# A change to a kernel

A Trainium2 kernel in raw Bass. Each change is traced through the code before it is run; then its result is given, and at the end why.

## The inputs

From the reference program:

~~~python
D_MODEL = 1024
BATCH = 1
SEQ = 512
DEPTH = 2
GRID_W = 64
CTX_LEN = 256
N_MIXERS = 2
N_A_LAYERS = (DEPTH + 1) // 2
N_B_LAYERS = DEPTH // 2
CHUNK = 64
EPS = 1e-6
N_MOD = 6
A_HEADS = 8
A_DK = D_MODEL // 16
A_DV = D_MODEL // 8
A_PROJ = 2 * A_HEADS * A_DK + 2 * A_HEADS * A_DV + 4 * A_HEADS
CONV_W = 5
B_HEADS = 8
B_DK = D_MODEL // B_HEADS
B_DV = D_MODEL // B_HEADS
B_PROJ = 2 * B_HEADS * B_DK + 2 * B_HEADS * B_DV
ROPE_BASE = 10000.0
N_EXPERTS = 16
EXPERT_FF = D_MODEL
CAPACITY_FACTOR = 2
DEPTH_2 = 1
MIX_WIDTH = D_MODEL
DA_HEADS = 4
DA_QK_DIM = 64
DA_V_DIM = 2 * DA_QK_DIM
DA_WIDTH = DA_HEADS * DA_V_DIM
GLA_HEADS = 4
GLA_V_DIM = 64
GLA_K_DIM = GLA_V_DIM // 2
GLA_WIDTH = GLA_HEADS * GLA_V_DIM
GLA_GATE_RANK = 16
GLA_GATE_NORM = 16.0
GLA_CHUNK = 64
POOL_WINDOWS = (2, 4, 8, 16)
POOL_GROUPS = 4
POOL_WIDTH = MIX_WIDTH - DA_WIDTH - GLA_WIDTH
POOL_GROUP_DIM = POOL_WIDTH // POOL_GROUPS
DA_Q_COLS = DA_HEADS * 2 * DA_QK_DIM
DA_V_COLS = DA_WIDTH
def setup_inputs(seed=0):
    out = dict(first_inputs(seed))
    for name, value in second_inputs(seed + 1).items():
        if name != "x":
            out[name + "_2"] = value
    return out
def setup_inputs(seed=0):
    import zlib
    import numpy as np
    out = dict(_drawn_inputs(seed))
    spreads = {}
    factors = {'norm_mix_g': 4.553,
     'norm_ffn_g': 4.888,
     'mlstm_conv_b': 8.0,
     'mlstm_igate_b': 8.0,
     'mlstm_head_norm_g': 5.833,
     'ret_group_norm_g': 8.0,
     'lambda_vecs_2': 5.166,
     'gla_gate_b_2': 5.596}
    for name, (base, spread) in spreads.items():
        noise = np.random.default_rng([zlib.crc32(name.encode()), seed]).standard_normal(out[name].shape)
        drawn = base * np.exp(spread * noise) if base else spread * noise
        out[name] = jnp.asarray(drawn.astype(out[name].dtype))
    for name, factor in factors.items():
        out[name] = (out[name] * factor).astype(out[name].dtype)
    return out
~~~

## The kernel

This version passes the check below. Parts that the changes do not touch are left out, as marked.

~~~python
from contextlib import ExitStack
import numpy as np
import concourse.bass as bass
from concourse import mybir
F32 = mybir.dt.float32
U32 = mybir.dt.uint32
ACT = mybir.ActivationFunctionType
ALU = mybir.AluOpType
AX_X = mybir.AxisListType.X
P = 128
D = 1024
KT = D // P
LAT, CTX = 512, 256
# ... lines 14 to 22 left out
EXPERTS = 16
CAP_LAT, CAP_CTX = 2 * LAT // EXPERTS, 2 * CTX // EXPERTS
GROUP = 32
# ... lines 26 to 65 left out
    def __init__(self, eng, sem, at=0):
        self.eng, self.sem, self.at = eng, sem, at
# ... lines 68 to 79 left out
        self.mod = sb("mod", [P, DEPTH, 2, N_MOD * KT, 1])
# ... lines 81 to 87 left out
        at = VEC_AT[name]
        return self.vec[:, at:at + n, 0]
def square_sums(ctx, nc, K, name, parts, ready, sq=None, pairs=False):
    if sq is None:
        sq = ctx.enter_context(nc.sbuf_tensor(f"{name}_sq", [P, 2, TOK], F32))
    def squares(act, sig, c=None):
        if pairs:
            which = [u for u in ((2 * c - 2, 2 * c - 1) if c < len(parts) // 2 - 1 else range(2 * c - 2, 2 * c + 2)) if u >= 0]
        else:
            which = range(len(parts))
        for u in which:
            k, a, b = parts[u]
            ready(act, sig, u)
            if u >= 2:
                act.wait_ge(sig["sq_summed"], u - 1)
            act.activation(sq[:, u % 2, a:b], K.x[:, k, a:b], ACT.Square).then_inc(sig["sq_squared"], 1)
    def sums(pool, sig):
        step = Steps(pool, sig["sq_summed"])
# ... lines 106 to 116 left out
        self.first = [0]
        for w, _, _ in layers:
# ... lines 119 to 123 left out
        self.sig = Signals(nc, name)
        self.landed = [self.sig[f"landed_{s}"] for s in range(self.SLOTS)]
        self.at = 0
        self.asked = 0
    def place(self, g):
        layer = max(n for n in range(len(self.layers)) if self.first[n] <= g)
        return layer, g - self.first[layer]
# ... lines 131 to 133 left out
        _, kt, cols = self.layers[self.at]
# ... lines 135 to 143 left out
    def wait(self, eng, c):
        g = self.first[self.at] + c
        eng.wait_ge(self.landed[g % self.SLOTS], 16 * (g // self.SLOTS + 1))
# ... lines 147 to 154 left out
        self.K, self.dram, self.sig, self.parts = K, dram, sig, parts
        self.w = sb("ada_w", [P, KT, D])
        self.row = sb("ada_row", [P, D // 4])
        self.ps, self.ps_t = pb("ada_ps", [P, 512]), pb("ada_pst", [P, 512])
    def products(self, pe, n, landed):
        sig = self.sig
# ... lines 161 to 175 left out
        sig, K = self.sig, self.K
        layer, part = self.parts[n]
        dve.wait_ge(sig["ada_turned"], n + 1)
        turned = self.ps_t[:, 0:2 * P].rearrange("p (b c r) -> p c b r", b=2, c=4)
        at = VEC_AT["ada_b"] + layer * 48 + part * KT
# ... lines 181 to 195 left out
    def __init__(self, nc, ctx, K, dram, sig, name, parts, room=None, rooms=None):
        sb = lambda n, s: ctx.enter_context(nc.sbuf_tensor(f"{name}_{n}", s, F32))
        self.K, self.dram, self.sig, self.parts = K, dram, sig, parts
        self.rooms = rooms or [(sb("ada_w", [P, 2, D])[:] if room is None else room).rearrange("p q (c n) -> p q c n", c=4)]
        self.row = sb("ada_row", [P, D // 4])
        self.bank = bank = ctx.enter_context(nc.psum_tensor(f"{name}_ada_ps", [P, 512], F32))
        self.ps, self.ps_t = bank[:, 0:256], bank[:, 256:512]
# ... lines 203 to 206 left out
        layer, part = self.parts[m // self.PIECES]
# ... lines 208 to 211 left out
        sig = self.sig
# ... lines 213 to 234 left out
        self.K, self.dram, self.sig, self.rooms = K, dram, Signals(nc, "late"), (sixth, last)
# ... lines 236 to 242 left out
        self.row, self.ps, self.ps_t = row, bank[:, 0:256], bank[:, 256:512]
    def tensor(self, pe):
        sig = self.sig
# ... lines 246 to 258 left out
        dve.tensor_copy(self.row[:], self.ps).then_inc(self.sig["row"], 1)
    def finish(self, dve):
        K = self.K
        dve.wait_ge(self.sig["turned"], 1)
        turned = self.ps_t.rearrange("p (b c r) -> p c b r", b=2, c=4)
# ... lines 264 to 267 left out
def first_stage(nc, K, dram, prefetch):
    sig = Signals(nc, "first")
    with ExitStack() as ctx:
        mods = Modulations(nc, ctx, K, dram, sig, "mod0", [(0, 1)])
        ps_q = ctx.enter_context(nc.psum_tensor("first_psq", [P, 1024], F32))
        ps_c = ctx.enter_context(nc.psum_tensor("first_psc", [P, 512], F32))
# ... lines 274 to 328 left out
def seven(nc, K, dram, name, feed, rhs, sums, evacuate, make=True, by_token=False, mods=(), room=None, on_scalar=None,
          after=None, beside=None, limit=None, norm=None):
    _, kt, cols = feed.layers[feed.at]
    pair = by_token or cols == P
    half, hk = rhs.shape[2] // 2, kt // 2
    width = cols if pair else cols // 2
    groups = feed.chunks() // (2 if pair else 1)
    per = half // P if by_token else 1
    items = [(g, t) for g in range(groups) for t in range(per)]
    N = width if by_token else half
    sig = Signals(nc, name)
# ... lines 340 to 355 left out
    with ExitStack() as ctx:
        S = ctx.enter_context(nc.sbuf_tensor(f"{name}_s", [P, 2, 3, hk, width], F32))
        keep = ctx.enter_context(nc.sbuf_tensor(f"{name}_keep", [P, 4, N], F32))
        first, fifth, U, V = (keep[:, n] for n in range(4))
        ps = ctx.enter_context(nc.psum_tensor(f"{name}_ps", [P, 7, 512], F32))
        side = SideModulations(nc, ctx, K, dram, sig, name, mods, room) if mods else None
        bank = lambda c, n: ps[:, 6 if n == 3 else 3 * (c % 2) + n, 0:N]
# ... lines 363 to 532 left out
    for room, n, half in rooms:
# ... lines 534 to 554 left out
    def __init__(self, K, segments, gain, shift, given=False, late=None):
        self.K, self.segments, self.gain, self.shift, self.given, self.late = K, segments, gain, shift, given, late
        self.tiles = segments[-1][1] // P
    def begin(self, nc, ctx, sig, name, ps, columns):
        self.sig, self.ps, self.columns = sig, ps, columns
# ... lines 560 to 562 left out
    def wait(self, eng, k):
        eng.wait_ge(self.sig["normed"], k + 1)
    def tensor(self, pe):
        K, sig = self.K, self.sig
# ... lines 567 to 577 left out
        K, sig = self.K, self.sig
# ... lines 579 to 593 left out
        K, sig, n = self.K, self.sig, self.tiles
# ... lines 595 to 614 left out
        self.K, self.once = K, once
    def begin(self, nc, ctx, sig, name, ps, columns):
        self.sig, self.ps = sig, ps
# ... lines 618 to 620 left out
    def wait(self, eng, k):
        eng.wait_ge(self.sig["normed"], k + 1)
# ... lines 623 to 628 left out
        K, sig = self.K, self.sig
# ... lines 630 to 634 left out
        K, sig = self.K, self.sig
# ... lines 636 to 651 left out
def modulated_norm(K, layer, part, segments, given=False, late=None):
    return Norm(K, segments, lambda r, k: K.gain[:, layer, part, r, k, :],
                lambda r, k: K.mod[:, layer, r, 3 * part * KT + k, :], given, late)
def sums_beside(ctx, nc, K, name, width):
    squares, sums = square_sums(ctx, nc, K, name, [(k, 0, width) for k in range(KT)],
                                lambda eng, sig, u: eng.wait_ge(sig["c12" if u % 2 == 0 else "c21"], u // 2 + 1), pairs=True)
    return {"scalar": squares, "gpsimd": sums}
def add_gated(K, layer, part):
    def evacuate(dve, step, n, a, b, psum, extra):
        cuts = [a] + [LAT] * (a < LAT < b) + [b]
        for a0, b0 in zip(cuts, cuts[1:]):
            gate = K.mod[:, layer, int(a0 >= LAT), (3 * part + 2) * KT + n, :]
            xv = K.x[:, n, a0:b0]
# ... lines 665 to 681 left out
GATE, UP, DOWN = 0, 1, 2
def route(nc, K, dram, layer, nt, streams, router, router_landed, sorting, sorting_landed, ids, shift_rows, first_gather,
# ... lines 684 to 686 left out
    sig = Signals(nc, name)
    with ExitStack() as ctx:
# ... lines 689 to 696 left out
        R = first_row[-1]
        G = sum(n for _, n in copies) // 2
# ... lines 699 to 702 left out
        place = sb("place", [R, 2 * 8])
# ... lines 704 to 712 left out
        turned = [ps[:, 0:G * EXPERTS].rearrange("p (g e) -> p g e", e=EXPERTS) for ps in (ps_l, ps_c)]
        offsets = ps_l[:, 96:96 + EXPERTS * len(streams)].rearrange("p (r e) -> p r e", e=EXPERTS)
        columns = ps_c[:, 0:nt]
# ... lines 716 to 721 left out
        units = [(tt, half) for tt in range(nt) for half in range(2)]
        with nc.Block(no_gpsimd_drain=True) as block:
# ... lines 724 to 731 left out
            def _(pe):
# ... lines 733 to 754 left out
                def turn_h(u):
                    tt, half = units[u]
                    pe.wait_ge(sig["gained"], 4 * half + 4)
# ... lines 758 to 771 left out
                for r in range(len(streams)):
                    for k in range(KT):
                        q, half = k // 2, k % 2
# ... lines 775 to 777 left out
                for n in range(2):
# ... lines 779 to 781 left out
                    mm.then_inc(sig["turned"], 1)
# ... lines 783 to 806 left out
            def _(pool):
                pool.wait_ge(sig["h_stored"], 16 * nt)
                pool.wait_ge(sig["ids"], len(streams))
                first_gather(pool)
            @block.vector
            def _(dve):
# ... lines 813 to 821 left out
                dve.tensor_copy(offset[:, 0:len(streams)], offset_ps).then_inc(sig["offset_out"], 1)
# ... lines 823 to 861 left out
                dve.tensor_tensor(lists[:, 0], spread(place), mine, ALU.mult).then_inc(sig["lists"], 1)
                dve.tensor_tensor(lists[:, 1], spread(best), mine, ALU.mult).then_inc(sig["lists"], 1)
                dve.wait_ge(sig["turned"], 1)
# ... lines 865 to 869 left out
                dve.tensor_copy(ids["place"][:, :, :, 0], turned[0])
                dve.wait_ge(sig["turned"], 2)
# ... lines 872 to 874 left out
    parts, at = [], 0
# ... lines 876 to 879 left out
class Experts:
    BESIDE = (((), (0, 1, 2), (3, 4, 11), (5, 6, 12)), ((0, 1, 2, 3, 4, 5, 6, 18), (10,), (11,), (12,)))
    def __init__(self, nc, K, dram, layer, room, slots):
        self.layer, self.room, self.SLOTS, self.dram = layer, room, slots, dram
        self.sig = Signals(nc, f"moe{layer}")
# ... lines 885 to 899 left out
        self.first_chunk = {what: 4 * n for n, what in enumerate(order)}
# ... lines 901 to 903 left out
    def home(self, n):
        at = self.slot(n)
        return self.homes[at] if at < self.SLOTS else self.guests[at - self.SLOTS]
    def wait(self, pe, n):
        pe.wait_ge(self.landed[self.slot(n)], 16 if n < self.AHEAD else 16 * ((n - self.AHEAD) // self.SLOTS + 2))
# ... lines 909 to 926 left out
def experts_stage(nc, K, dram, layer, segments, W):
    nt = LT if len(segments) == 1 else TT
    both = nt == TT
    ns = CAP_LAT + (CAP_CTX if both else 0)
    G = ns // GROUP
    name = f"moe{layer}"
    streams = [(0, LT, 0, CAP_LAT)] + ([(LT, TT, CAP_LAT, ns)] if both else [])
    h_rows = dram[f"h_rows{layer}"]
    QUARTER = D // 4
    LAST, LATE = EXPERTS - 1, EXPERTS - 2
    first_chunk = W.first_chunk
    used_up = lambda e, part: first_chunk[e, part] + 4
    with ExitStack() as ctx:
# ... lines 940 to 942 left out
        place = sb("place", [P, G, EXPERTS, 1])
        for n in range(len(W.homes), W.SLOTS):
            W.homes.append(sb(f"slot_{n}", [P, 2, D])[:])
        sig = W.sig
# ... lines 947 to 960 left out
        with ExitStack() as sub:
            sbs = lambda n, s: sub.enter_context(nc.sbuf_tensor(f"{name}_{n}", s, F32))
            xs = sbs("xs", [P, 2, G, QUARTER])
            silu, hid, hid_t = sbs("silu", [P, G, QUARTER]), sbs("hid", [P, G, QUARTER]), sbs("hid_t", [P, G, QUARTER])
            y = sbs("y", [P, G, QUARTER]) if both else None
            count = sbs("count", [P, LAT])
            alone_y = (tail[:, G * QUARTER:3 * G * QUARTER].rearrange("p (a g n) -> p a g n", a=2, g=G) if both else
                       sbs("alone_y", [P, 2, G, QUARTER]))
            last_y = alone_y[:, LAST % 2]
            onehot = sbs("onehot", [P, 2, G, LAT])
            sq = W.room[:, 0:4 * D].rearrange("p (n t) -> p n t", t=LAT)
# ... lines 972 to 975 left out
            kept_sums = sbs("kept_sums", [P, len(streams) * P])
            acc_tok = K.h[:].rearrange("p k t -> p (k t)")[:, 0:nt * D].rearrange("p (t c) -> p t c", c=D)
            lat_ps = lambda part: ps[:, 2 * part]
            ctx_ps = lambda part: ps[:, 2 * part + 1, 0:QUARTER]
            def group_ps(part, g):
                return ps[:, 2 * part, g * QUARTER:(g + 1) * QUARTER] if g < 2 else ctx_ps(part)
            def product(pe, e, part, chunks=range(4), groups=range(G)):
                for c in chunks:
                    n = first_chunk[e, part] + c
                    W.wait(pe, n)
                    weights = W.home(n)
                    if len(weights.shape) == 3:
                        weights = weights.rearrange("p m (q c) -> p m q c", q=4)
                    for m in range(2):
                        k = 2 * c + m
                        for g in groups:
                            turned = hid_t[:, g] if part == DOWN else xs[:, e % 2, g]
                            for q in range(4):
                                mm = pe.matmul(group_ps(part, g)[32 * q:32 * q + 32], turned[:, k * GROUP:(k + 1) * GROUP],
                                               weights[:, m, q],
                                               start=(k == 0 and g != 1), stop=(k == KT - 1), skip_group_check=True)
# ... lines 997 to 1009 stand in the diff
                    sp.dma_start(count[:], dram["count"]).then_inc(sig["count"], 16)
                    for n in range(W.AHEAD, len(W.source)):
                        last_user = n - W.AHEAD if n < W.AHEAD + W.SLOTS else n - W.SLOTS
                        sp.wait_ge(sig["w_used"], last_user + 1)
                        W.load(sp, n)
                @block.gpsimd
                def _(pool):
                    def add_up(e):
# ... lines 1018 to 1020 left out
                        if e >= 1:
                            pool.wait_ge(sig["added"], 16 * G * e)
                        acc = dram[f"acc{layer}"]
                        for g in range(G):
                            pool.indirect_dma_start(out=acc, out_offset=bass.IndirectOffsetOnAxis(rows_id[:, g, e:e + 1], 0),
                                                    in_=y[:, g], in_offset=None, compute_op=ALU.add).then_inc(sig["added"], 16)
                    for e in range(LAST):
                        pool.wait_ge(sig["xs"], G + e)
                        gather(pool, e + 1)
                        if both and e >= 1:
                            add_up(e - 1)
                @block.tensor
                def _(pe):
                    def add_alone(e, batch):
                        at = ROUND * ALONE.index(e) + batch[0] // 4
                        if at >= 1:
                            pe.wait_ge(sig["alone_summed"], 4 * at)
                        if both:
                            for u in batch:
                                r, dt = units[u]
                                t0, t1, _, _ = streams[r]
                                for tt in range(t0, t1):
# ... lines 1043 to 1074 stand in the diff
                        pe.wait_ge(sig["xs"], g + 1)
                        product(pe, 0, GATE, groups=(g,))
                    for e in range(LAST):
                        if e >= 1:
                            pe.wait_ge(sig["hid"], e)
                        product(pe, e, UP)
                        if not both and e >= 1:
                            pe.wait_ge(sig["onehot"], G * e)
                            pe.wait_ge(sig["y"], e)
                            add_alone(e - 1, batches[0])
                        pe.wait_ge(sig["xs"], G + e + 1)
                        pe.wait_ge(sig["silu"], e + 1)
                        product(pe, e + 1, GATE)
                        if not both and e >= 1:
                            add_alone(e - 1, batches[1])
                        pe.wait_ge(sig["hid_t"], e + 1)
                        if e >= 1:
# ... lines 1092 to 1118 stand in the diff
                    mm.then_inc(sig["sums_turned"], 1)
                @block.scalar
                def _(act):
                    def gate(e):
                        act.wait_ge(sig["w_used"], used_up(e, GATE))
                        if e >= 1:
                            act.wait_ge(sig["hid"], e)
                        ins = act.activation(silu[:, 0:2].rearrange("p g c -> p (g c)"), lat_ps(GATE), ACT.Silu)
                        if both:
                            ins = act.activation(silu[:, 2], ctx_ps(GATE), ACT.Silu)
                        ins.then_inc(sig["silu"], 1)
                    gate(0)
                    for e in range(LAST):
                        gate(e + 1)
                        if not both:
                            act.wait_ge(sig["w_used"], used_up(e, DOWN))
                            act.activation(alone_y[:, e % 2].rearrange("p g c -> p (g c)"), lat_ps(DOWN),
                                           ACT.Copy).then_inc(sig["y"], 1)
                    if both:
# ... lines 1138 to 1153 stand in the diff
                        ins = act.activation(kept_sums[0:rows, r * P:(r + 1) * P], ps[0:rows, 7, r * P:(r + 1) * P], ACT.Copy)
                    ins.then_inc(sig["sums_kept"], 1)
                    act.wait_ge(sig["sums_turned"], 1)
                    act.activation(K.total[:, 0:nt, 0], sums_by_token[:, :, 0], ACT.Sqrt, bias=K.col("eps"),
                                   scale=1.0 / D).then_inc(sig["root"], 1)
                @block.vector
                def _(dve):
                    def fill_onehot(e):
# ... lines 1162 to 1172 stand in the diff
                        if batch[0] == 0 and at:
# ... lines 1174 to 1180 stand in the diff
                    def turn_first():
                        for g in range(G):
                            dve.wait_ge(sig[f"first_rows_{g}"], 16)
                            shift_and_wait(rows[:, g], shift_rows[:, g // 2])
                            dve.transpose(xs[:, 0, g], rows[:, g]).then_inc(sig["xs"], 1)
                    def turn_rows(e):
                        dve.wait_ge(sig["gathered"], 16 * G * e)
                        shift_and_wait(rows[:, 0:2], shift_rows[:, 0:1].to_broadcast([P, 2, QUARTER]))
                        if both:
                            shift_and_wait(rows[:, 2], shift_rows[:, 1])
                        if e >= 2:
                            dve.wait_ge(sig["w_used"], used_up(e - 2, UP))
# ... lines 1193 to 1196 left out
                    if not both:
                        dve.wait_ge(sig["weigh"], 1)
                        dve.tensor_tensor(weigh[:, :, 1], K.cols("final_g", KT), K.cols("final_g", KT),
                                          ALU.mult).then_inc(sig["weigh"], 1)
                    dve.wait_ge(sig["count"], 16)
                    dve.memset(kept_sums[:], 0.0).then_inc(sig["kept_clear"], 1)
                    if both:
                        fill_onehot(LATE)
                        fill_onehot(LAST)
# ... lines 1206 to 1211 stand in the diff
                                                silu[:, 0:2].rearrange("p g c -> p (g c)"), lat_ps(UP), ALU.mult)
                        if both:
                            ins = dve.tensor_tensor(hid[:, 2], silu[:, 2], ctx_ps(UP), ALU.mult)
                        ins.then_inc(sig["hid"], 1)
                        dve.wait_ge(sig["hid"], e + 1)
# ... lines 1217 to 1225 stand in the diff
                            dve.wait_ge(sig["w_used"], used_up(e, DOWN))
                            dve.tensor_copy(alone_y[:, 0, 0:2].rearrange("p g c -> p (g c)"), lat_ps(DOWN))
                            dve.tensor_copy(alone_y[:, 0, 2], ctx_ps(DOWN)).then_inc(sig["y"], 1)
                        elif e < LATE:
                            dve.wait_ge(sig["w_used"], used_up(e, DOWN))
                            if e >= 1:
                                dve.wait_ge(sig["added"], 16 * G * e)
                            for g in range(G):
# ... lines 1234 to 1249 stand in the diff
                    dve.reciprocal(K.total[:, 0:nt, 0], K.total[:, 0:nt, 0])
        sig.release()
ORDER = ([4, 5, 0, 1, 2, 3], [5, 4, 3, 2, 1, 0])
def in_sequence(t, d, seg):
    rows = slice(32 * d, 32 * d + HEADS)
    if d == 0:
        return t[rows, CTX:TOK] if seg == 0 else t[rows, 0:CTX]
    return t[rows, TOK - 1:CTX - 1:-1] if seg == 0 else t[rows, CTX - 1::-1]
def mlstm_gates(nc, ctx, K, dram, w, landed, gate_rows, gate_tok, v, chunks):
    R = 32 + HEADS
    sb = lambda n, s: ctx.enter_context(nc.sbuf_tensor(f"gates_{n}", s, F32))
    E = chunks["E"]
    ig, fg, ya, yb, yc, lf, zero = (E[0:R, n // 2, n % 2] for n in range(7))
    weights = chunks["W"][1][0:R]
    top_in, decay = sb("top_in", [R, TT]), sb("decay", [R, TT])
    ps = ctx.enter_context(nc.psum_tensor("gates_ps", [P, 1024], F32))
    ps_t = ctx.enter_context(nc.psum_tensor("gates_pst", [P, 2, 512], F32))
    turned = [ps_t[:, n, 0:m * TT * R].rearrange("p (u r) -> p u r", r=R) for n, m in ((0, 2), (1, 1))]
# ... lines 1268 to 1276 left out
    def turn(pe, sig):
# ... lines 1278 to 1281 left out
        mm.then_inc(sig["turned"], 1)
# ... lines 1283 to 1290 left out
    def chain(dve, step, sig):
# ... lines 1292 to 1303 left out
        F, g, G = ya, yb, yc
# ... lines 1305 to 1326 left out
    def keep_turned(dve, sig):
        dve.wait_ge(sig["turned"], 1)
        dve.tensor_copy(gate_tok[:, 0:2 * TT], turned[0])
        dve.tensor_copy(gate_tok[:, 2 * TT:3 * TT], turned[1])
    def store(pool, sig):
        pool.wait_ge(sig["m_exp"], 1)
        for d in range(2):
            rows, to = slice(32 * d, 32 * d + HEADS), slice(d * HEADS, (d + 1) * HEADS)
            pool.dma_start(dram["top_scratch"][to], gate_rows[rows, 1]).then_inc(sig["stored"], 16)
            pool.dma_start(dram["weight_scratch"][to], weights[rows, 0]).then_inc(sig["stored"], 16)
# ... lines 1337 to 1347 left out
def mlstm_values(nc, K, dram, feed, qk, v, o, gate_rows, gate_tok, gate_w, gate_w_landed, chunks, o_slots):
    _, kt, cols = feed.layers[feed.at]
    pairs = feed.chunks() * TT // 2
    BUFFERS = 3
    sig = Signals(nc, "v")
# ... lines 1353 to 1357 left out
    with ExitStack() as ctx:
# ... lines 1359 to 1361 left out
        ps = ctx.enter_context(nc.psum_tensor("v_ps", [P, 3, 512], F32))
        product = lambda u: ps[:, u % BUFFERS].rearrange("p (m n) -> p m n", m=2)
        with nc.Block() as block:
            @block.sync
            def _(sp):
# ... lines 1367 to 1375 left out
                sp.wait_ge(sig["turned"], 1)
# ... lines 1377 to 1385 left out
            def _(pe):
                gates["logits"](pe, sig)
                for u in range(pairs):
                    c, m = divmod(2 * u, TT)
                    feed.wait(pe, c)
# ... lines 1391 to 1404 left out
            def _(act):
                gates["exponential"](act, sig)
                for u in range(pairs):
                    c, m = divmod(2 * u, TT)
                    act.wait_ge(sig["pair_done"], u + 1)
                    act.activation(v[:, m:m + 2, 2 * c:2 * c + 2, 0:DV], product(u).rearrange("p m (h c) -> p m h c", h=2),
                                   ACT.Copy).then_inc(sig["psum_free"], 1)
# ... lines 1412 to 1436 left out
def convolve(K, qk, conv, dve, sig, c, before=0):
# ... lines 1438 to 1461 left out
    sig = chunks["sig"]
# ... lines 1463 to 1474 left out
    sig, E = chunks["sig"], chunks["E"]
    act.wait_ge(sig["masked"], h + 1)
    for t in tiles:
        at = slice(t * P, (t + 1) * P)
# ... lines 1479 to 1481 left out
def scale_q(dve, chunks, qk, p):
    sig, W = chunks["sig"], chunks["W"]
# ... lines 1484 to 1487 left out
def mlstm_attention(nc, K, dram, qk, v, o, gate_room, gate_tok, feed, o_slots, chunks):
    sig, E, W, decay = (chunks[n] for n in ("sig", "E", "W", "decay"))
# ... lines 1490 to 1492 left out
    place = [[ORDER[d].index(t) for t in range(TT)] for d in range(2)]
    with ExitStack() as ctx:
        sb = lambda n, s: ctx.enter_context(nc.sbuf_tensor(f"mlstm_{n}", s, F32))
        room = feed.slots[:, 2:4].rearrange("p s n -> p (s n)")
# ... lines 1497 to 1506 left out
        half = lambda h: slice(A_DK * (h % 2), A_DK * (h % 2 + 1))
        unit = lambda h, q: 3 * h + q
# ... lines 1509 to 1520 left out
        with nc.Block() as block:
# ... lines 1522 to 1537 left out
            def _(pe):
# ... lines 1539 to 1571 left out
                def o_piece(u):
# ... lines 1573 to 1579 left out
                    for k in range(4 * part, 4 * part + 4):
                        mm = pe.matmul(ps_g[:, 0:TOK // 2], w[:, k], K.h[:, k, a:a + TOK // 2], start=(k == 0), stop=(k == KT - 1),
                                       skip_group_check=True)
# ... lines 1583 to 1587 left out
                def outs(h, q):
# ... lines 1589 to 1601 left out
                    for b in range(2):
                        t = 2 * q + b
                        for d in range(2):
                            if q < 2 and h + 1 < HEADS and 2 * b + d < 3:
                                score(h + 1, 3 * q + 2 * b + d)
                            if place[d][t]:
                                mm = pe.matmul(out(n)[:, b, d], W[p % 2][half(h), d, tile(t)],
                                               state[half(h), p % 2, d, place[d][t] - 1], start=False, stop=True,
                                               skip_group_check=True)
# ... lines 1611 to 1645 left out
            def _(act):
# ... lines 1647 to 1652 left out
                def squares(h, tiles):
                    act.wait_ge(sig["normed"], unit(h, 3))
                    for t in tiles:
                        if h:
                            act.wait_ge(sig["squared"], TT * (h - 1) + t + 1)
                        act.activation(K.sumsq[:, tile(t)], y[h][:, t], ACT.Square, accum_out=ss[:, h, t:t + 1]
                                       ).then_inc(sig["squared"], 1)
# ... lines 1660 to 1673 left out
                EARLY, LATE, ALL = range(3), range(3, TT), range(TT)
# ... lines 1675 to 1807 left out
MLSTM_ROOMS = (3 * TOK, KT * (TOK + 6), TT * HEADS * (DV + 1), KT * TOK, Feed.SLOTS * KT * CHUNK_COLS)
def mlstm_layer(nc, K, dram, W):
    with ExitStack() as ctx:
# ... lines 1811 to 1824 left out
        with ExitStack() as sub:
            sbs = lambda n, s: sub.enter_context(nc.sbuf_tensor(f"mlstm_{n}", s, F32))
# ... lines 1827 to 1892 left out
        xv = x[:, 4 * u:4 * u + 4, 0:LAT]
# ... lines 1894 to 1926 left out
RETENTION_ROOMS = (HEADS * LAT, TT * D, HEADS * LAT, HEADS * TOK, Feed.SLOTS * KT * CHUNK_COLS)
# ... lines 1928 to 1949 left out
        places, at = [], 0
# ... lines 1951 to 1954 left out
        later, sooner, once, ctx_f, near_x, _, sq, rstd, ctx_x = places
# ... lines 1956 to 1995 left out
        sig = rsig
# ... lines 1997 to 2177 left out
    N, W, NB = LAT // C, GLA_HEADS * GLA_DV, 5 * P
    units = [(h, i) for h in range(H) for i in (range(LT) if h < H - 1 else reversed(range(LT)))]
# ... lines 2180 to 2190 left out
        ps = ctx.enter_context(nc.psum_tensor("hym_ps", [P, 8, 512], F32))
# ... lines 2192 to 2688 left out
    def add(dve, step, n, a, b, psum, extra):
        xv = K.x[:, n, a:b]
        if extra is not None:
            step(dve.tensor_tensor(xv, xv, extra, ALU.add))
        return dve.tensor_tensor(xv, xv, psum, ALU.add)
# ... lines 2694 to 2700 left out
        sig = Signals(nc, "hym")
# ... lines 2702 to 2717 left out
        product = ctx.enter_context(nc.sbuf_tensor("ff_product", [P, 4, LAT // 2], F32))
        first, others = silu_behind(ff, LAT)
# ... lines 2720 to 2745 left out
        K = Kept(nc, ctx)
# ... lines 2747 to 2767 left out
    where = np.where(p[:, None] < 64, (t // 64)[None, :], (t % 64)[None, :]).astype(f)
# ... lines 2769 to 2802 left out
    row = np.arange(96)
# ... lines 2804 to 2824 left out
    two = lambda v: np.concatenate([v.reshape(64, 1)] * 2, 0)
# ... lines 2826 to 2846 left out
    for layer in range(DEPTH):
# ... lines 2848 to 2880 left out
    for layer in range(DEPTH):
# ... lines 2882 to 2891 left out
~~~

## The check

Each version is built for the chip and then run in the instruction-level simulator with its race detector on. The run must end, and the outputs must be finite and agree with the reference within bounds. A version can fail by a data race, a semaphore race, a deadlock, NaN or inf, wrong values, a read of memory that it has not written, or a refusal by the build. The simulator fills memory that was never written with NaN and refuses most reads of bytes that still belong to an earlier tile.

## Change 1, to the kernel above

~~~diff
--- before.py
+++ after.py
@@ -997,13 +997,19 @@
                     if groups[-1] == G - 1:
                         mm.then_inc(sig["w_used"], 1)
             units = [(r, dt) for r in range(len(streams)) for j in range(2) for dt in range(j, KT, 2)]
-            BANKS, DOWN_BANKS = 7, (2 * DOWN, 2 * DOWN + 1)
-            bank = lambda u: (6 + u) % BANKS
+            at_end = [unit for unit in units if unit[0] == 1] + [(0, 4 * half + d) for half in range(2) for d in (1, 3, 0, 2)]
+            end_banks = ((3, 6, 0, 1, 5, 3, 6, 0) + (1, 5, 3, 6, 4, 0, 1, 5)) if both else (0, 1, 3, 5, 6, 4, 0, 1)
+            half_bank = (2 * DOWN, 2 * UP)
+            ctx_units = range(0, len(at_end) - KT)
+            ctx_batches = [ctx_units[b:b + 4] for b in range(0, len(ctx_units), 4)]
+            half_units = [range(len(ctx_units) + 4 * half, len(ctx_units) + 4 * half + 4) for half in range(2)]
             room = lambda u: ((6, 7, 0, 1) if both else (1, 3, 5, 6))[u % 4]
             ALONE = (LATE,) if both else tuple(range(LAST))
             ROUND = len(units) // 4
             batches = [range(b, b + 4) for b in range(0, len(units), 4)]
-            span = lambda u: (streams[units[u][0]][1] - streams[units[u][0]][0]) * P
+            tiles = lambda r: streams[r][1] - streams[r][0]
+            span = lambda u: tiles(units[u][0]) * P
+            end_span = lambda u: tiles(at_end[u][0]) * P
             with nc.Block() as block:
                 @block.sync
                 def _(sp):
@@ -1043,32 +1049,69 @@
                                     pe.matmul(ps[:, room(u), (tt - t0) * P:(tt - t0 + 1) * P],
                                               acc_tok[:, tt, dt * P:(dt + 1) * P], K.ident[:], start=(tt == t0), stop=False,
                                               skip_group_check=True)
-                        spread_result(batch, alone_y[:, e % 2], e % 2, room, not both, "alone_turned")
-                    def spread_result(batch, result, which, place, begin, done):
-                        r = units[batch[0]][0]
-                        groups = range(streams[r][2] // GROUP, streams[r][3] // GROUP)
-                        for g in groups:
-                            for u in batch:
-                                dt = units[u][1]
+                        for g in range(G):
+                            of_g = [u for u in batch if streams[units[u][0]][2] <= g * GROUP < streams[units[u][0]][3]]
+                            for u in of_g:
+                                r, dt = units[u]
                                 quad = slice(32 * (dt // 2), 32 * (dt // 2) + 32)
-                                mm = pe.matmul(ps[:, place(u), 0:span(u)], result[quad, g, (dt % 2) * P:(dt % 2 + 1) * P],
-                                               onehot[quad, which, g, 0:span(u)], start=(begin and g == groups[0]),
-                                               stop=(g == groups[-1]), skip_group_check=True)
-                                if g == groups[-1]:
-                                    mm.then_inc(sig[done], 1)
-                    def add_last(batch):
+                                last = g == streams[r][3] // GROUP - 1
+                                mm = pe.matmul(ps[:, room(u), 0:span(u)], alone_y[quad, e % 2, g, (dt % 2) * P:(dt % 2 + 1) * P],
+                                               onehot[quad, e % 2, g, 0:span(u)], start=(not both and g == 0), stop=last,
+                                               skip_group_check=True)
+                                if last:
+                                    mm.then_inc(sig["alone_turned"], 1)
+                    def last_half(half, chunks):
+                        for c in chunks:
+                            n = first_chunk[LAST, DOWN] + c
+                            W.wait(pe, n)
+                            weights = W.home(n)
+                            if len(weights.shape) == 3:
+                                weights = weights.rearrange("p m (q c) -> p m q c", q=4)
+                            for m in range(2):
+                                k = 2 * c + m
+                                for g in range(2):
+                                    for q in range(2):
+                                        quad = 32 * (2 * g + q)
+                                        mm = pe.matmul(ps[quad:quad + 32, half_bank[half], 0:QUARTER],
+                                                       hid_t[:, g, k * GROUP:(k + 1) * GROUP], weights[:, m, 2 * half + q],
+                                                       start=(k == 0), stop=(k == KT - 1), skip_group_check=True)
+                        if chunks[-1] == 3:
+                            mm.then_inc(sig["last_half"], 1)
+                    def bank_is_free(u):
+                        users = [v for v in range(u) if end_banks[v] == end_banks[u]]
+                        if users:
+                            pe.wait_ge(sig["summed"], users[-1] + 1)
+                    def spread_context(batch):
                         for u in batch:
-                            if u >= BANKS:
-                                pe.wait_ge(sig["summed"], u - BANKS + 1)
-                        spread_result(batch, last_y, LAST % 2, bank, True, "turned")
+                            bank_is_free(u)
+                        for u in batch:
+                            dt = at_end[u][1]
+                            quad = slice(32 * (dt // 2), 32 * (dt // 2) + 32)
+                            pe.matmul(ps[:, end_banks[u], 0:end_span(u)], last_y[quad, 2, (dt % 2) * P:(dt % 2 + 1) * P],
+                                      onehot[quad, LAST % 2, 2, 0:end_span(u)], start=True, stop=True,
+                                      skip_group_check=True).then_inc(sig["turned"], 1)
+                    def spread_half(half):
+                        for u in half_units[half]:
+                            bank_is_free(u)
+                        of = {at_end[u][1] - 4 * half: u for u in half_units[half]}
+                        for last, turn in enumerate((((0, 0), (2, 0), (1, 1), (3, 1)), ((1, 0), (3, 0), (0, 1), (2, 1)))):
+                            for d, g in turn:
+                                quad = slice(32 * (2 * g + d // 2), 32 * (2 * g + d // 2) + 32)
+                                mm = pe.matmul(ps[:, end_banks[of[d]], 0:LAT], last_y[quad, half, (d % 2) * P:(d % 2 + 1) * P],
+                                               onehot[quad, LAST % 2, g, 0:LAT], start=(last == 0), stop=(last == 1),
+                                               skip_group_check=True)
+                                mm.then_inc(sig["turned" if last else "half_begun"], 1)
+                            if not last:
+                                pe.wait_ge(sig["half_begun"], 4 * half + 4)
                     def token_sums(batch):
                         for u in batch:
-                            r, dt = units[u]
-                            t0, t1, _, _ = streams[r]
+                            r, dt = at_end[u]
                             pe.wait_ge(sig["squared"], u + 1)
-                            for q in range(t1 - t0):
+                            for q in range(tiles(r)):
+                                first = min(v for v in range(len(at_end)) if q < tiles(at_end[v][0]))
+                                final = max(v for v in range(len(at_end)) if at_end[v][0] == r)
                                 mm = pe.matmul(ps[32 * q:32 * q + 32, 7, r * P:(r + 1) * P], weigh[:, dt],
-                                               sq[:, u % 8, q * P:(q + 1) * P], start=(u == 0), stop=(dt == KT - 1),
+                                               sq[:, u % 8, q * P:(q + 1) * P], start=(u == first), stop=(u == final),
                                                skip_group_check=True)
                             mm.then_inc(sig["sq_summed"], 1)
                     for g in range(G):
@@ -1092,27 +1135,49 @@
                             pe.wait_ge(sig["y"], e)
                         product(pe, e, DOWN)
                     pe.wait_ge(sig["hid"], LAST)
-                    product(pe, LAST, UP)
+                    product(pe, LAST, UP, range(4) if both else range(1))
                     if both:
                         pe.wait_ge(sig["sum_landed"], 16)
                     pe.wait_ge(sig["onehot"], G * (2 if both else LAST))
                     pe.wait_ge(sig["y"], LAST)
                     pe.wait_ge(sig["silu"], EXPERTS)
                     add_alone(LATE, batches[0])
+                    if not both:
+                        product(pe, LAST, UP, range(1, 4))
+                        add_alone(LATE, batches[1])
                     pe.wait_ge(sig["hid_t"], EXPERTS)
-                    for c in range(4):
-                        product(pe, LAST, DOWN, range(c, c + 1))
-                        if c + 1 < len(batches):
-                            add_alone(LATE, batches[c + 1])
-                    pe.wait_ge(sig["onehot"], G * (2 if both else EXPERTS))
-                    pe.wait_ge(sig["alone_summed"], len(units) * len(ALONE))
-                    pe.wait_ge(sig["last_y"], len(streams))
-                    add_last(batches[0])
-                    add_last(batches[1])
-                    for b, batch in enumerate(batches):
-                        token_sums(batch)
-                        if b + 2 < len(batches):
-                            add_last(batches[b + 2])
+                    if both:
+                        product(pe, LAST, DOWN, groups=(2,))
+                        add_alone(LATE, batches[1])
+                        last_half(0, range(0, 2))
+                        add_alone(LATE, batches[2])
+                        last_half(0, range(2, 3))
+                        add_alone(LATE, batches[3])
+                        last_half(0, range(3, 4))
+                        last_half(1, range(0, 1))
+                        pe.wait_ge(sig["alone_summed"], len(units) * len(ALONE))
+                        pe.wait_ge(sig["last_ctx"], 1)
+                        spread_context(ctx_batches[0])
+                        last_half(1, range(1, 2))
+                        spread_context(ctx_batches[1])
+                        last_half(1, range(2, 3))
+                        pe.wait_ge(sig["last_lat"], 1)
+                        spread_half(0)
+                        token_sums(ctx_batches[0])
+                        last_half(1, range(3, 4))
+                        token_sums(ctx_batches[1])
+                    else:
+                        last_half(0, range(4))
+                        last_half(1, range(0, 2))
+                        pe.wait_ge(sig["onehot"], G * EXPERTS)
+                        pe.wait_ge(sig["alone_summed"], len(units) * len(ALONE))
+                        pe.wait_ge(sig["last_lat"], 1)
+                        spread_half(0)
+                        last_half(1, range(2, 4))
+                    pe.wait_ge(sig["last_lat"], 2)
+                    spread_half(1)
+                    for half in range(2):
+                        token_sums(half_units[half])
                     pe.wait_ge(sig["sums_kept"], 1)
                     for r in range(len(streams)):
                         mm = pe.transpose(ps[:, 6, r * P:(r + 1) * P], kept_sums[:, r * P:(r + 1) * P], K.ident[:])
@@ -1138,16 +1203,25 @@
                         act.wait_ge(sig["added"], 16 * G * LATE)
                         act.dma_start(acc_tok, dram[f"acc{layer}"].rearrange("(t p a) c -> p t (a c)", p=P, a=4)
                                       ).then_inc(sig["sum_landed"], 16)
-                    act.wait_ge(sig["w_used"], used_up(LAST, DOWN))
-                    act.activation(last_y[:, 0:2].rearrange("p g c -> p (g c)"), lat_ps(DOWN), ACT.Copy).then_inc(sig["last_y"], 1)
-                    for u, (r, dt) in enumerate(units):
-                        t0, t1, _, _ = streams[r]
-                        act.wait_ge(sig["summed"], u + 1)
-                        if u >= 8:
-                            act.wait_ge(sig["sq_summed"], u - 7)
-                        act.activation(sq[:, u % 8, 0:span(u)], K.x[:, dt, t0 * P:t1 * P], ACT.Square).then_inc(sig["squared"], 1)
                     act.activation(table[:], K.col("eps"), ACT.Sqrt)
-                    act.wait_ge(sig["sq_summed"], len(units))
+                    def keep_half(half):
+                        act.wait_ge(sig["last_half"], half + 1)
+                        act.activation(last_y[:, half], ps[:, half_bank[half], 0:QUARTER], ACT.Copy).then_inc(sig["last_lat"], 1)
+                    def squares(batch):
+                        for u in batch:
+                            r, dt = at_end[u]
+                            t0, t1, _, _ = streams[r]
+                            act.wait_ge(sig["summed"], u + 1)
+                            if u >= 8:
+                                act.wait_ge(sig["sq_summed"], u - 7)
+                            act.activation(sq[:, u % 8, 0:end_span(u)], K.x[:, dt, t0 * P:t1 * P], ACT.Square
+                                           ).then_inc(sig["squared"], 1)
+                    keep_half(0)
+                    squares(ctx_units)
+                    keep_half(1)
+                    for half in range(2):
+                        squares(half_units[half])
+                    act.wait_ge(sig["sq_summed"], len(at_end))
                     act.wait_ge(sig["kept_clear"], 1)
                     for r, (t0, t1, _, _) in enumerate(streams):
                         rows = 32 * (t1 - t0)
@@ -1162,11 +1236,10 @@
                         for g in range(G):
                             dve.tensor_scalar(onehot[:, e % 2, g], count[:], place[:, g, e, :], gates[:, g, e, :], ALU.is_equal,
                                               ALU.mult).then_inc(sig["onehot"], 1)
-                    def add(u, where):
-                        r, dt = units[u]
+                    def add(r, dt, where):
                         t0, t1, _, _ = streams[r]
                         xv = K.x[:, dt, t0 * P:t1 * P]
-                        return dve.scalar_tensor_tensor(xv, ps[:, where, 0:span(u)], K.mod[:, layer, r, 5 * KT + dt, :], xv,
+                        return dve.scalar_tensor_tensor(xv, ps[:, where, 0:tiles(r) * P], K.mod[:, layer, r, 5 * KT + dt, :], xv,
                                                         ALU.mult, ALU.add)
                     def add_alone(e, batch):
                         at = len(units) * ALONE.index(e)
@@ -1174,7 +1247,7 @@
                             dve.wait_ge(sig["alone_summed"], at)
                         for u in batch:
                             dve.wait_ge(sig["alone_turned"], at + u + 1)
-                            add(u, room(u)).then_inc(sig["alone_summed"], 1)
+                            add(*units[u], room(u)).then_inc(sig["alone_summed"], 1)
                     step = Steps(dve, sig["shifted"])
                     def shift_and_wait(to, by):
                         step(dve.tensor_tensor(to, to, by, ALU.add))
@@ -1206,6 +1279,9 @@
                     for e in range(EXPERTS):
                         if e < LAST:
                             turn_rows(e + 1)
+                        elif not both:
+                            add_alone(LATE, batches[0])
+                            fill_onehot(LAST)
                         dve.wait_ge(sig["w_used"], used_up(e, UP))
                         dve.wait_ge(sig["silu"], e + 1)
                         ins = dve.tensor_tensor(hid[:, 0:2].rearrange("p g c -> p (g c)"),
@@ -1217,9 +1293,10 @@
                         dve.transpose(hid_t[:].rearrange("p g c -> p (g c)"),
                                       hid[:].rearrange("p g c -> p (g c)")).then_inc(sig["hid_t"], 1)
                         if not both:
-                            if e >= 1:
+                            if 1 <= e < LAST:
                                 add_alone(e - 1, batches[0])
-                            fill_onehot(e)
+                            if e < LAST:
+                                fill_onehot(e)
                             if e >= 1:
                                 add_alone(e - 1, batches[1])
                         elif e == LATE:
@@ -1234,16 +1311,15 @@
                                 ins = dve.tensor_scalar(y[:, g], group_ps(DOWN, g), gates[:, g, e, :], None, ALU.mult)
                             ins.then_inc(sig["y"], 1)
                     if both:
-                        for batch in batches:
+                        add_alone(LATE, batches[0])
+                        dve.wait_ge(sig["w_used"], used_up(LAST, DOWN))
+                        dve.tensor_copy(last_y[:, 2], ctx_ps(DOWN)).then_inc(sig["last_ctx"], 1)
+                        for batch in batches[1:]:
                             add_alone(LATE, batch)
-                    if both:
-                        dve.wait_ge(sig["w_used"], used_up(LAST, DOWN))
-                        dve.tensor_copy(last_y[:, 2], ctx_ps(DOWN)).then_inc(sig["last_y"], 1)
-                    for u in range(len(units)):
+                    dve.wait_ge(sig["alone_summed"], len(units) * len(ALONE))
+                    for u, (r, dt) in enumerate(at_end):
                         dve.wait_ge(sig["turned"], u + 1)
-                        if u == 0:
-                            dve.wait_ge(sig["alone_summed"], len(units) * len(ALONE))
-                        add(u, bank(u)).then_inc(sig["summed"], 1)
+                        add(r, dt, end_banks[u]).then_inc(sig["summed"], 1)
                     dve.wait_ge(sig["root"], 1)
                     if not both:
                         dve.tensor_copy(K.total[:, 0:nt, 1], sums_by_token[:, :, 1])
~~~

### Trace

1. Hunks in order.
- Constants: `BANKS`, `bank` go; `at_end`, `end_banks`, `half_bank = (2*DOWN, 2*UP)` = (4, 2), `ctx_units`, `half_units`, `tiles`, `end_span` come.
- Tensor helpers: `spread_result` is folded into `add_alone`; `last_half`, `bank_is_free`, `spread_context`, `spread_half` are new; `token_sums` follows `at_end`.
- Tensor tail: new interleaving for both cases, with new semaphores `last_half`, `half_begun`, `last_ctx`, `last_lat`.
- Scalar tail: one copy of `last_y[:, 0:2]` becomes two `keep_half`; squares are batched.
- Vector: `add` takes (r, dt); the one-stream case moves `add_alone(LATE, batches[0])` and `fill_onehot(LAST)` to before the last `hid`; the two-stream tail is reordered.

2. Tables. With both streams, `units` has 16 entries, and `at_end` is 8 context units (dt 0,2,4,6,1,3,5,7) then latent dt 1,3,0,2,5,7,4,6. `end_banks` is 3,6,0,1,5,3,6,0 | 1,5,3,6,4,0,1,5. With one stream, `at_end` has 8 and banks are 0,1,3,5,6,4,0,1; `ctx_units` is empty and `half_units` are 0..3 and 4..7. G is 3 or 2: latent groups 0 and 1 and context group 2. Counts match.

3. Does `last_half` compute the same product in a legal position? Originally group g occupies columns g*256 of bank 4, quadrant q holding output columns q*256. Now quadrant 2g+q of bank `half_bank[half]` holds output quarter 2*half+q of group g. Output start 32*(2g+q), M=32, `start=(k == 0)` per quadrant; each group has its own quadrant, so no start clears another. Reading: `last_y[quad, half, ...]` with quad 32*(2g+d//2) and column (d%2)*128 is output column (2*half+d//2)*256+(d%2)*128 = (4*half+d)*128. That is dt = 4*half+d. Correct.

4. Do the onehot rows agree? Onehot is compared from `place[:, g, e, :]`, and the old code read `onehot[quad, which, g]` at quad dt//2 with the same token rows, so every quadrant carries the 32 tokens of group g. The new quad 2g+d//2 reads the same group g with a different quadrant: same values, provided place is replicated over quadrants, which the old use over all dt already needs. Both operands share a quadrant.

5. `last_y` is `alone_y[:, LAST % 2]` = slot 1. Who else uses it? With one stream, expert 13 uses slot 1 and LATE = 14 uses slot 0. `keep_half(0)` writes slot 1 after `last_half` 1, which is after the tensor engine's earlier reads for expert 13 in program order; matmuls finish in order. With both, slot 1 is in `tail`; the left-out definition and its overlaps are unchanged. `last_y[:, 2]` is written by the Vector engine after `w_used`.

6. Does `w_used` still reach the values waited for? With both, `product(pe, LAST, DOWN, groups=(2,))` ends each chunk with `groups[-1] == G - 1`, four increments, so `used_up(LAST, DOWN)` is met, when first_chunk of (LAST, DOWN) is last. The later latent re-reads happen after the increment: could a load overwrite those slots? Loads wait for `last_user = n - SLOTS`; the last expert's DOWN chunks are the last in the source if the order is by expert, so none follows. Part order is left out, but e's wait pattern agrees. With one stream `last_half` gives no `w_used`; who waits for it? Scalar's old wait is gone, and Vector's `used_up(LAST, DOWN)` sits under both.

7. One stream, UP split: `product(pe, LAST, UP, range(1))`, then batches[0], then chunks 1..3. UP accumulates in bank 2; `add_alone` uses rooms 1,3,5,6. GATE bank 0, UP 2, DOWN 4. No overlap. Vector: at e = LAST, `add_alone(LATE, batches[0])` waits `alone_turned`, at = 8*14 = 112, up to 116. Tensor emits them after `onehot` G*LAST = 30, `y` 15, `silu` 16. Vector fills onehot of 14 at e=14; Scalar issues y(14) after `w_used` of DOWN(14), and gate(15) before it, which waits for `hid` 15, given at e=14. No cycle. Tensor's own `add_alone` waits `alone_summed` 4*at with at = 2*14 = 28, i.e. 112: Vector's 13-expert batches[1] at e=14 gives 8*14 = 112. Good.

8. `fill_onehot(LAST)` writes slot 1 before the last `hid`. Readers of slot 1 are expert 13's matmuls; the Vector engine waited on `alone_turned` for all eight of expert 13 at e=14. Those increments sit on the last g only, but matmuls complete in order. Closed. Then at e=15: `if e >= 1: add_alone(14, batches[1])`, after `hid_t` 16. Tensor issues batches[1] before waiting `hid_t`; its `alone_summed` wait is 116, met before. Good.

9. One stream banks in the tail. `last_half(0)` writes bank 4, whose last DOWN(14) reader is Scalar's y copy, `y` 15 waited. `last_half(1)` writes bank 2: its reader is Vector `hid` for 15, before `hid_t` 16, waited. `spread_half(0)` writes banks 0,1,3,5: bank 0 GATE was read by Scalar gate(15), `silu` 16 waited; 1,3,5 by `alone_summed` 120. `spread_half(1)` writes 6,4,0,1: bank 6 free; bank 4 read by `keep_half(0)`, covered by `last_lat` 1; banks 0 and 1 by `bank_is_free` waits `summed` 1 and 2. Meanwhile bank 2 is untouched. Good.

10. Both streams. First, rooms 6,7,0,1. batches[0] runs after `silu`; bank 0 has been read, bank 1 is the GATE context, also. `DOWN` groups=(2,) writes bank 5, whose LATE reader is Vector's `y`, waited at 15. `last_half(0)` writes bank 4, same. `last_half(1)` bank 2 by `hid_t` 16. `spread_context` batch 0 uses 3,6,0,1: bank 3 is UP context, read for `hid`; 6,0,1 by `alone_summed` 16. Batch 1: 5,3,6,0: bank 5 read by the `last_ctx` copy; 3,6,0 wait `summed` 1,2,3.

11. Then does Vector progress? It adds batches[0], copies ctx after `w_used`, then adds batches 1..3. Tensor emits batches[1] after DOWN of group 2, waiting `alone_summed` 4. Batches 2 and 3 wait 8 and 12. No cycle. Latent half 0: units 8..11, banks 1,5,3,6, waits on units 3,4,5,6, `summed` 4..7. Half 1: units 12..15 banks 4,0,1,5; bank 4 free through `last_lat` 1; 0 waits unit 7, 1 unit 8, 5 unit 9. Bank 7 is a room and then the token sums: all alone adds are waited first.

12. `spread_half` order: first turn (d,g) = (0,0),(2,0),(1,1),(3,1); second gives (1,0),(3,0),(0,1),(2,1). Each d meets g=0 and g=1 once. The increments on `turned` come in order d = 1,3,0,2, matching `at_end` order, so Vector's u+1 holds. The two matmuls of one d come from row quadrants d//2 and 2+d//2, different row tiles into one bank; the `half_begun` wait for 4*half+4 separates them. Within a turn, banks differ. In `spread_context` all units have separate banks.

13. Row tile hazards in `add_alone`: for one unit, g=0 and g=1 use the same quad; with both, the identity matmul is K=128 before it, as formerly. New order loops g outer, u by filter; batch streams are uniform, so the same sequence.

14. `token_sums`: `first` for q in 0..1 with both is u=0, for q≥2 it is unit 8, whose start clears bank 7 in quadrant q (2,3) alone. Context r=1 starts columns 128.. in quadrants 0,1; latent units then write columns 0..127 with start False in quadrants 0,1. Bits there: cleared by u=0's start and never set at columns 0..127, so they overwrite. `final` is 7 and 15. The region in columns 128..255 of quadrants 2,3 is not read (`rows` = 32*2). Good.

15. Square ring: Scalar `u >= 8` waits `sq_summed` u-7. Tensor: ctx sums 0..3 come after `spread_half(0)`, which waits `summed` 4..7 from Vector; Vector needs `turned` 7, already emitted. `keep_half(1)` follows `squares(ctx_units)`, needing only `summed` 8. Then tensor's ctx sums 4..7 need `squared` 8. `last_half` 2 comes before that. No cycle. `keep_half(0)` precedes `squares`, and `last_half` 1 precedes `spread_context`.

16. `sq` shares `W.room`, and Scalar now squares while `last_half(1, ...)` still reads weights. Before, every square followed the whole last DOWN product. With both streams, `squares(ctx_units)` waits only for `summed` 1..8, while chunks 1..3 of the second half may still be unread. Do chunks of (LAST, DOWN) live in `W.room[:, 0:4 * D]`? The lines that fill `homes` and define `slot` are left out, so it cannot be followed. With one stream `ctx_units` is empty and `keep_half(1)` puts every square after all of DOWN; closed there.

17. Build legality. `last_half` outputs are 256 fp32 columns, one bank; `end_span` is at most 512. Scalar and Vector read PSUM and write SBUF. `act.activation(table[:], ..., ACT.Sqrt)` moves earlier; the Trainium skill says Copy-like cheap functions appear in every set, and a load precedes any activation that needs one, so values hold. Scalar's `keep_half(0)` reads bank 4 while the tensor engine writes bank 2; `keep_half(1)` reads bank 2 when half 1 is complete. No two engines share a bank there.

18. Weighing. Bank reuse, semaphore counts, start flags, quadrant mapping and the row-tile wait close on printed lines, but for what steps 4 and 6 take from left-out lines. The riskiest new access on these lines is the second matmul into each end bank from another row quadrant, closed by `pe.wait_ge(sig["half_begun"], 4 * half + 4)`. What stays open is the early `sq` write against weight slots in `W.room`, which would be a data race if they overlap; the printed lines do not show it. The forecast is a pass, with a data race as the alternative.

Verdict before the run: it passes the check (chance of passing: 68 in 100).

### Result

The version passed the check. It also gave the right result on a Trainium2 chip.

## Why change 1 passed

A near version failed with a data race:

~~~text
PsumBankConflict: PSUM bank conflict (core 0): PE WRITE(moe0_ps) and the earlier PE WRITE(moe0_ps) both use PSUM bank 1, partitions 0-31, and nothing orders them: the earlier instruction is PE instruction #6105 and engine PE is only synchronized with PE instructions through #6093. PSUM collision: two Tensor Engine matmuls from different row tiles (stationary operands at SBUF partitions 64 and 0, tiling mode 32x128) write the same PSUM bank quadrant (partitions 0-127 and 0-127) without ordering. The PE array runs different row tiles of one tiling mode concurrently; on trn2 this is NRT error 1004 (PSUM_COLLISION) at 4 or more fp32 columns per matmul and silently wrong sums at 1-2 columns.
[cut]
~~~

From that version to this one:

~~~diff
--- before.py
+++ after.py
@@ -1101,6 +1101,7 @@
                                                onehot[quad, LAST % 2, g, 0:LAT], start=(last == 0), stop=(last == 1),
                                                skip_group_check=True)
-                                if last:
-                                    mm.then_inc(sig["turned"], 1)
+                                mm.then_inc(sig["turned" if last else "half_begun"], 1)
+                            if not last:
+                                pe.wait_ge(sig["half_begun"], 4 * half + 4)
                     def token_sums(batch):
                         for u in batch:
~~~

The most fragile place is `spread_half`. Each latent end bank now gets two matmuls from different row quadrants: `quad` is 32 * (2 * g + d // 2), so d = 1 reads partitions 64 in the first turn (g = 1) and partitions 0 in the second (g = 0).

The line that keeps this right is `pe.wait_ge(sig["half_begun"], 4 * half + 4)`. The first turn increments `half_begun` four times per half, so the wait reaches 4 and then 8 only when all four opening matmuls have completed. Within one turn the four banks differ.

The near version had neither the increment nor the wait. Its message names bank 1 of `moe0_ps` and stationary operands at partitions 64 and 0. That likely is d = 1 of half 0: unit 8, `end_banks` 1. Unit 14 in half 1 also uses bank 1, with the quadrants in the other order.

The rule is stated in the message and in the Trainium skill's PSUM page: two TensorE writes from different row tiles of one tiling mode into one bank quadrant need software ordering. Both give error 1004 or silently wrong sums. Queue order alone does not supply it.

The trace in hindsight. The forecast was right. Step 12 decided it: it named the two row quadrants and the `half_begun` wait, which the near version's message confirms.

One false statement, also in step 12: "In `spread_context` all units have separate banks". The eight context units use 3,6,0,1,5,3,6,0, so banks 3, 6 and 0 repeat. Only each batch of four is distinct; the repeats wait for `summed` 1, 2 and 3, as step 10 had counted.

Step 16 left open a race between early `sq` writes and weights in `W.room`; the pass reports none, though the layout of `homes` stays unprinted. Steps 4 and 6 rest on left-out lines (how `place` is replicated and the chunk order). Step 13 leans on the former sequence for the identity matmul.

To carry over. When a change makes two matmuls of one tiling mode from different row quadrants write one PSUM bank quadrant, check that a semaphore wait that covers the first one's completion, or an explicit drain, stands between them, and that a wait's count covers every bank of the round.
